# A change to a kernel

A Trainium2 kernel in raw Bass. Each change is traced through the code before it is run; then its result is given, and at the end why.

## The inputs

From the reference program:

~~~python
D_MODEL = 1024
BATCH = 1
SEQ = 2048
DEPTH = 2
DEC_BATCH = 8
DEC_SEQ = 8
PAST_LEN = 8192
PAGE_SIZE = 128
N_EVEN = (DEPTH + 1) // 2
N_ODD = DEPTH // 2
A_WIDTH = D_MODEL // 2
A_HEAD_DIM = 64
A_HEADS = A_WIDTH // A_HEAD_DIM
A_DECAY_RANK = 64
A_ICLR_RANK = 64
A_SHIFT_W = 3 * A_WIDTH + A_DECAY_RANK + A_ICLR_RANK
GN_EPS = 64e-5
B_WIDTH = D_MODEL // 2
CONV_W = 3
EVEN_IN_W = A_SHIFT_W + A_WIDTH + 4 * B_WIDTH
EVEN_MIX_W = A_WIDTH + B_WIDTH
C_GROUPS = ((128, 1), (512, 4), (2048, 16))
N_C_GROUPS = len(C_GROUPS)
C_HEADS = 8
C_HEAD_DIM = 64
C_WIDTH = C_HEADS * C_HEAD_DIM
C_QKV_W = 3 * N_C_GROUPS * C_WIDTH
ODD_IN_W = C_QKV_W + C_WIDTH
ATTN_BLOCK = 128
LN_EPS = 1e-5
DEEPNORM_ALPHA = (2 * DEPTH) ** 0.25
DEEPNORM_BETA = (8 * DEPTH) ** -0.25
kernel_name = 'hybrid_rwkv7_shortconv_dilated_swa_step'
_drawn_inputs = setup_inputs
def setup_inputs(seed: int = 0) -> dict:
    key = jax.random.key(seed)
    ks = jax.random.split(key, 32)
    nrm = lambda k, shape, s: jax.random.normal(k, shape, jnp.float32) * s
    kv_shape = lambda w: (N_ODD, DEC_BATCH, min(w, PAST_LEN), 2, C_HEADS, C_HEAD_DIM)
    return {
        'x_prompt': nrm(ks[0], (BATCH, SEQ, D_MODEL), 1.0),
        'x_sample': nrm(ks[1], (DEC_BATCH, DEC_SEQ, D_MODEL), 1.0),
        'state_rwkv': nrm(ks[2], (N_EVEN, DEC_BATCH, A_HEADS, A_HEAD_DIM, A_HEAD_DIM), 0.1),
        'state_shift': nrm(ks[3], (N_EVEN, DEC_BATCH, A_SHIFT_W), 1.0),
        'state_conv': nrm(ks[4], (N_EVEN, DEC_BATCH, CONV_W - 1, B_WIDTH), 1.0),
        'cache_kv_w128': nrm(ks[5], kv_shape(128), 1.0),
        'cache_kv_w512': nrm(ks[6], kv_shape(512), 1.0),
        'cache_kv_w2048': nrm(ks[7], kv_shape(2048), 1.0),
        'even_w_in': nrm(ks[8], (N_EVEN, D_MODEL, EVEN_IN_W), D_MODEL ** -0.5),
        'even_w_out': nrm(ks[9], (N_EVEN, EVEN_MIX_W, D_MODEL), EVEN_MIX_W ** -0.5 * DEEPNORM_BETA),
        'rwkv_mu': jax.random.uniform(ks[10], (N_EVEN, A_SHIFT_W), jnp.float32),
        'rwkv_w0': -1.0 + nrm(ks[11], (N_EVEN, A_WIDTH), 0.5),
        'rwkv_w2': nrm(ks[12], (N_EVEN, A_DECAY_RANK, A_WIDTH), 0.1),
        'rwkv_a0': nrm(ks[13], (N_EVEN, A_WIDTH), 0.1),
        'rwkv_a2': nrm(ks[14], (N_EVEN, A_ICLR_RANK, A_WIDTH), 0.1),
        'rwkv_k_k': 0.85 + nrm(ks[15], (N_EVEN, A_WIDTH), 0.02),
        'rwkv_k_a': 1.0 + nrm(ks[16], (N_EVEN, A_WIDTH), 0.02),
        'rwkv_r_k': nrm(ks[17], (N_EVEN, A_HEADS, A_HEAD_DIM), 0.1),
        'rwkv_gn_g': 1.0 + nrm(ks[18], (N_EVEN, A_WIDTH), 0.02),
        'rwkv_gn_b': nrm(ks[19], (N_EVEN, A_WIDTH), 0.02),
        'conv_w': nrm(ks[20], (N_EVEN, CONV_W, B_WIDTH), CONV_W ** -0.5),
        'odd_w_in': nrm(ks[21], (N_ODD, D_MODEL, ODD_IN_W), D_MODEL ** -0.5),
        'odd_w_out': nrm(ks[22], (N_ODD, C_WIDTH, D_MODEL), C_WIDTH ** -0.5 * DEEPNORM_BETA),
        'ln_g': 1.0 + nrm(ks[23], (DEPTH, D_MODEL), 0.02),
        'ln_b': nrm(ks[24], (DEPTH, D_MODEL), 0.02),
    }
def setup_inputs(seed=0):
    import zlib
    import numpy as np
    out = dict(_drawn_inputs(seed))
    spreads = {}
    factors = {}
    for name, (base, spread) in spreads.items():
        noise = np.random.default_rng([zlib.crc32(name.encode()), seed]).standard_normal(out[name].shape)
        drawn = base * np.exp(spread * noise) if base else spread * noise
        out[name] = __import__('jax').numpy.asarray(drawn.astype(out[name].dtype))
    for name, factor in factors.items():
        out[name] = (out[name] * factor).astype(out[name].dtype)
    return out
~~~

## The kernel

This version passes the check below. Parts that the changes do not touch are left out, as marked.

~~~python
import concourse.bass as bass
from concourse import mybir
from contextlib import ExitStack
FP32 = mybir.dt.float32
FP32R = mybir.dt.float32r
ALU = mybir.AluOpType
ACT = mybir.ActivationFunctionType
AX = mybir.AxisListType
P = 128
D = 1024
KD = D // P
SEQ = 2048
NPT = SEQ // P
DB, DT = 8, 8
NS = DB * DT
# ... lines 16 to 18 left out
H, HD = 8, 64
AW = H * HD
SHIFT_W = 3 * AW + 2 * HD
EVEN_W = SHIFT_W + AW + 4 * AW
NG = 3
ODD_W = 3 * NG * AW + AW
PAD = 2
R0, K0, V0, L0, ZA0, B0, C0, HH0, ZB0 = 0, AW, 2 * AW, 3 * AW, SHIFT_W, SHIFT_W + AW, SHIFT_W + 2 * AW, \
    SHIFT_W + 3 * AW, SHIFT_W + 4 * AW
SLOTS = 2
def each_tile(eng, body, tail=True):
# ... lines 30 to 34 left out
class Sems(dict):
    def __init__(self, nc, ctx, phase, names, own={}):
        self.nc, self.own = nc, own
        self.update(own)
        for n in names.split():
            self[n] = ctx.enter_context(nc.semaphore(f"{phase}_{n}"))
        ctx.callback(self.clear)
    def clear(self):
        with self.nc.Block() as block:
            @block.sync
            def _(sp):
                for n, sem in self.items():
                    if n not in self.own:
                        sp.sem_clear(sem)
def transpose_in(nc, x_prompt, x_sample, x_high, x_low, ident, p_pad, ps_pad, state_shift, state_conv, sw):
    with ExitStack() as ctx:
# ... lines 51 to 57 left out
        def _(pool):
# ... lines 59 to 65 left out
            for dst, src in ((p_pad[0:PAD, C0:C0 + 2 * AW], zeros[:, 0:2 * AW]), (p_pad[PAD - 1:PAD, 0:SHIFT_W], zeros[0:1, :]),
                             (ps_pad[:, 0:PAD, HH0:HH0 + AW], ones[:]), (ps_pad[:, 0:PAD, C0:HH0], state_conv),
                             (ps_pad[:, PAD - 1, 0:SHIFT_W], state_shift)):
                pool.dma_start(dst, src).then_inc(s["padded"], 16)
            pool.wait_ge(s["padded"], 16 * 5)
        @block.sync
        def _(sp):
            def load(t, b, u):
                sp.wait_ge(s["transposed"], t + 1)
                src = x_prompt[0, bass.ds(t * P, P), :] if u is not PAIRS else x_sample.rearrange("b t d -> (b t) d")
                rows = P if u is not PAIRS else NS
                sp.dma_start(xin[0:rows, b, :], src).then_inc(s[f"x_loaded{b}"], 16)
            each_tile(sp, load)
        @block.tensor
        def _(pe):
            pe.sem_inc(s["transposed"], SLOTS)
            pe.wait_ge(s["ident"], 1)
            def turn(t, b, u):
                rows = P if u is not PAIRS else NS
                pe.wait_ge(s[f"x_loaded{b}"], 16 * (u + 1))
                pe.wait_ge(s["split"], 2 * t + 2)
# ... lines 87 to 95 left out
        def _(dve):
            dve.sem_inc(s["split"], 2 * SLOTS)
            def low(t, b, u):
                for i, (src, high, dst) in enumerate(halves(t, b, P if u is not PAIRS else NS)):
                    dve.wait_ge(s["high"], 2 * t + i + 1)
                    nc.vector.tensor_tensor(dst, src, high.bitcast(FP32), ALU.subtract).then_inc(s["split"], 1)
            each_tile(dve, low)
        @block.scalar
        def _(act):
            def high(t, b, u):
                act.wait_ge(s["transposed"], t + 1 + SLOTS)
                for src, dst, _ in halves(t, b, P if u is not PAIRS else NS):
                    nc.scalar.copy(dst, src).then_inc(s["high"], 1)
            each_tile(act, high)
def project_in(nc, ph, x_high, x_low, w, cw, n_chunks, p_prompt, p_sample, sw, beside=None):
    NB = 4
    PER = NPT // NB
    with ExitStack() as ctx:
# ... lines 114 to 119 left out
        s = Sems(nc, ctx, ph, "one w_high w_split chunk_done tile_done even_out odd_out "
                              "stored0 stored1 stored2 stored3 stored4",
                 {f"w_loaded{b}": sw[f"{ph}_w_loaded{b}"] for b in range(SLOTS)})
        n_even, n_odd = NPT // 2 + 1, NPT // 2
        def each_chunk(eng, body):
            with eng.Fori(0, n_chunks // 2) as i:
# ... lines 126 to 129 left out
        def _(pool):
            def load(c, b, u):
                pool.wait_ge(s["w_split"], c + 1)
                pool.wait_ge(s["chunk_done"], c + 1)
                pool.dma_start(wc[:], w[:, bass.ds(c * cw, cw)].rearrange("(k p) n -> p k n", p=P))\
                    .then_inc(s[f"w_loaded{b}"], 16)
                pool.wait_ge(s[f"w_loaded{b}"], 16 * (u + 1))
                nc.gpsimd.tensor_tensor(w_high[:, b, :, :].rearrange("p k n -> p (k n)"), wc[:].rearrange("p k n -> p (k n)"),
                                        one[:].broadcast_to([P, KD * cw]), ALU.mult).then_inc(s["w_high"], 1)
                pool.wait_ge(s["w_high"], c + 1)
                nc.gpsimd.tensor_tensor(w_low[:, b, :, :], wc[:], w_high[:, b, :, :].bitcast(FP32), ALU.subtract)\
                    .then_inc(s["w_split"], 1)
# ... lines 142 to 144 left out
            each_chunk(pool, load)
        @block.tensor
        def _(pe):
            pe.sem_inc(s["chunk_done"], SLOTS)
            def chunk(c, b, u):
                pe.wait_ge(s["w_split"], c + 2)
                for t in range(NTILE):
                    bank, rows = (t % NB, P) if t < NPT else (NB, NS)
                    if t % 2 == 0:
                        pe.wait_ge(s["even_out"], c * n_even + 1 + (max(t - NB + 2, 0) // 2))
                    else:
                        pe.wait_ge(s["odd_out"], c * n_odd + 1 + (max(t - NB + 1, 0) // 2))
                    for k in range(KD):
                        for i, (x, y) in enumerate(((x_high, w_high), (x_high, w_low), (x_low, w_high))):
                            mm = nc.tensor.matmul(ps[bank][0:rows, 0:cw], x[:, k, t * P:t * P + rows], y[:, b, k, :],
                                                  start=(k == 0 and i == 0), stop=(k == KD - 1 and i == 2))
                    if t < NPT:
                        mm.then_inc(s["tile_done"], 1)
# ... lines 163 to 169 stand in the diff
                    beside(eng, u)
                for t in range(parity, NTILE, 2):
                    bank, rows = (t % NB, P) if t < NPT else (NB, NS)
                    if t < NPT:
                        eng.wait_ge(s["tile_done"], c * NPT + t + 1)
                        eng.wait_ge(s[f"stored{bank}"], 16 * (c * PER + t // NB) + 1)
                    else:
                        eng.wait_ge(s["chunk_done"], c + 1 + SLOTS)
                        eng.wait_ge(s[f"stored{bank}"], 16 * c + 1)
                    copy(stage[0:rows, bank, :], ps[bank][0:rows, 0:cw]).then_inc(out_sem, 1)
# ... lines 180 to 189 stand in the diff
                sp.sem_inc(s[f"stored{b}"], 1)
            def chunk(c, b, u):
                for t in range(NTILE):
                    bank, rows = (t % NB, P) if t < NPT else (NB, NS)
                    if t % 2 == 0:
                        sp.wait_ge(s["even_out"], c * n_even + t // 2 + 2)
                    else:
                        sp.wait_ge(s["odd_out"], c * n_odd + t // 2 + 2)
                    cols = bass.ds(c * cw, cw)
                    dst = p_prompt[t * P:t * P + rows, cols] if t < NPT else p_sample[:, :, cols]
                    sp.dma_start(dst, stage[0:rows, bank, :]).then_inc(s[f"stored{bank}"], 16)
            each_chunk(sp, chunk)
            for b in range(NB):
                sp.wait_ge(s[f"stored{b}"], 16 * n_chunks * PER + 1)
            sp.wait_ge(s[f"stored{NB}"], 16 * n_chunks + 1)
CHUNK = 64
NCH = P // CHUNK
HP = H // 2
# ... lines 208 to 217 left out
    before = same & (i[:, None] < i[None, :])
# ... lines 219 to 225 left out
class Chain:
    def __init__(self, eng, sem, per_tile):
        self.eng, self.sem, self.per_tile = eng, sem, per_tile
    def start(self, t, n=0):
        self.t, self.n = t, n
    def __call__(self, ins):
        self.n += 1
        ins.then_inc(self.sem, 1)
        self.eng.wait_ge(self.sem, self.t * self.per_tile + self.n)
# ... lines 235 to 244 left out
def even_mix(nc, ident, p_pad, ps_pad, consts, state_rwkv, rw, conv_w, y_prompt, y_sample, scan_in, scan_y,
             state_p_out, state_s_out, shift_p_out, shift_s_out, conv_p_out, conv_s_out, sw):
    mu, w0, w2, a0, a2, k_k, k_a, r_k, gn_g, gn_b = rw
    with ExitStack() as ctx:
        def sb(name, shape):
            return ctx.enter_context(nc.sbuf_tensor(f"em_{name}", shape, FP32))
# ... lines 251 to 272 left out
        AM = sb("AM", [P, H, 4, P])
# ... lines 274 to 292 left out
        sa = AM[:, 7, 0, 0:32]
# ... lines 294 to 315 left out
        def walk(eng, step, peeled=1):
# ... lines 317 to 328 left out
        def _(sp):
            row = lambda a: a.rearrange("(o n) -> o n", o=1)
            sp.wait_ge(s["zero"], 2)
            def load(t, b):
                n = rows_of(t)
                for dst, j, lo, hi in ((cur, 0, 0, EVEN_W), (ps, 1, 0, SHIFT_W)):
                    src = (ps_pad[:, PAD - j:PAD - j + DT, lo:hi] if n == NS else p_pad[bass.ds(t * P + PAD - j, P), lo:hi])
                    sp.dma_start(dst[0:n, b, :], src).then_inc(s[f"loaded{b}"], 16)
            def load_ch(t):
                n = rows_of(t)
                for dst, j in ((ch1, 1), (ch2, 2)):
                    src = ps_pad[:, PAD - j:PAD - j + DT, C0:ZB0] if n == NS else p_pad[bass.ds(t * P + PAD - j, P), C0:ZB0]
                    sp.dma_start(dst[0:n, :], src).then_inc(s["ch_loaded"], 16)
            def store(t, b):
                sp.wait_ge(s["gated"], t + 1)
                n = rows_of(t)
                dst = y_sample if n == NS else y_prompt[bass.ds(t * P, P), :]
                sp.dma_start(dst, yout[0:n, b, :]).then_inc(s["stored"], 16)
            load(0, 0)
            load_ch(0)
            for dst, src in ((mu_b[:], row(mu)), *[(par[:, j, :], row(a)) for j, a in
                             enumerate((w0, a0, k_k, k_a, r_k.rearrange("h d -> (h d)"), gn_g, gn_b,
                                        conv_w[0], conv_w[1], conv_w[2]))]):
                sp.dma_start(dst, src.broadcast_to([P, src.shape[1]])).then_inc(s["cst"], 16)
# ... lines 353 to 355 left out
            sp.sem_inc(s["stored"], 32)
# ... lines 357 to 378 left out
            sp.wait_ge(s["stored"], 16 * (NTILE + 2))
            sp.wait_ge(s["state_out"], 16 * STATE_OUTS)
        @block.gpsimd
        def _(pool):
            g = nc.gpsimd
            ch_s, ch_c, ch_f = (Chain(pool, s[f"pool_{c}"], n) for c, n in (("s", 2), ("c", 11), ("f", 2)))
            g.memset(w2a2[:].rearrange("p a n -> p (a n)"), 0.0).then_inc(s["zero"], 1)
            g.memset(ZR[:].rearrange("p a b c d -> p (a b c d)"), 0.0).then_inc(s["zero"], 1)
            g.memset(half[:], -0.5).then_inc(s["half"], 1)
            pool.wait_ge(s["half"], 1)
            pool.wait_ge(s["zero"], 2)
            pool.wait_ge(s["cst"], 16 * CSTS)
            def shift(t, b, u):
# ... lines 392 to 401 left out
                g.tensor_tensor(x[:, 0:V0], x[:, 0:V0], c[:, 0:V0], ALU.add).then_inc(s["shifted"], 1)
# ... lines 403 to 408 left out
            def conv(t, b):
# ... lines 410 to 426 left out
                pool.wait_ge(s["stored"], 16 * (t + 1))
# ... lines 428 to 461 left out
            def step(t, b, u):
# ... lines 463 to 469 left out
                if isinstance(t, int) and t == NPT - 2:
                    pool.dma_start(conv_p_out, u0[P - 2:P, :]).then_inc(s["conv_out"], 16)
                    pool.wait_ge(s["conv_out"], 16)
            walk(pool, step)
            for q in range(DB):
                pool.dma_start(conv_s_out[q], u0[DT * q + DT - 2:DT * q + DT, :]).then_inc(s["conv_s_out"], 16)
# ... lines 476 to 483 left out
            pool.wait_ge(s["conv_s_out"], 16 * DB)
        @block.vector
        def _(dve):
# ... lines 487 to 491 left out
            def prep_k(t, b):
# ... lines 493 to 495 left out
                v.tensor_tensor(kk[0:n], ps[0:n, b, K0:V0], par[0:n, KK, :], ALU.mult).then_inc(s["kk"], 1)
# ... lines 497 to 506 left out
            def prep_kp(t, b):
                n = rows_of(t)
                k, a = ps[0:n, b, K0:V0], wa[0:n, AW:]
                dve.wait_ge(s["tanh"], t + 1)
# ... lines 511 to 516 left out
            def prep_ld(t):
                n = rows_of(t)
                dve.wait_ge(s["tanh"], t + 1)
# ... lines 520 to 914 left out
def project_out(nc, ph, ident, y_prompt, y_sample, width, w, x_prompt, x_sample, ln_g, ln_b, out_prompt, out_sample, xT=None):
    KW = width // P
    HALF = D // 2
    with ExitStack() as ctx:
        def sb(name, shape):
            return ctx.enter_context(nc.sbuf_tensor(f"{ph}_{name}", shape, FP32))
# ... lines 921 to 935 left out
        def _(sp):
# ... lines 937 to 940 left out
            def load_x(t, b, last=False):
                sp.wait_ge(s["stored"], 16 * (t + 1))
# ... lines 943 to 946 left out
            def store(t, b, last=False):
                sp.wait_ge(s["normed"], t + 1)
                dst = out_sample if last else out_prompt[bass.ds(t * P, P), :]
                sp.dma_start(dst, res[0:rows(last), b, :]).then_inc(s["stored"], 16)
            sp.sem_inc(s["stored"], 16 * SLOTS)
# ... lines 952 to 954 left out
            for dst, a in ((g_b, ln_g), (b_b, ln_b)):
                sp.dma_start(dst[:], a.rearrange("(o n) -> o n", o=1).broadcast_to([P, D])).then_inc(s["w"], 16)
# ... lines 957 to 968 left out
            sp.wait_ge(s["stored"], 16 * (NTILE + 2))
# ... lines 970 to 1062 left out
        def _(act):
            def tile(t, b, u, last=False):
# ... lines 1065 to 1067 left out
                for j in range(KW // 4):
                    nc.scalar.copy(yT[:, 4 * j:4 * j + 4, 0:n], bank[j][:].rearrange("p (k t) -> p k t", t=P)[:, :, 0:n])\
                        .then_inc(s[f"yT{j}"], 1)
            def behind(t, b, last=False):
                if xT is not None:
                    act.wait_ge(s["x_T"], t + 1 + SLOTS)
                    for src, high, _ in halves(t, rows(last)):
                        nc.scalar.copy(high, src).then_inc(s["x_high"], 1)
# ... lines 1076 to 1094 left out
SCALE = HD ** -0.5
NEG = -1e30
ST_W = AW + 2 * H
# ... lines 1098 to 1102 left out
def window_attention(nc, ident, p1, mask_in, stats_out, sw, beside):
    VS = 4
    HEADS = ((0, 1), (2, 3), (4, 5), (6, 7))
    with ExitStack() as ctx:
        def sb(name, shape):
            return ctx.enter_context(nc.sbuf_tensor(f"wa_{name}", shape, FP32))
        mask = sb("mask", [P, 2 * P])
        q_in, k_in = sb("q", [P, SLOTS, AW]), sb("k", [P, SLOTS, AW])
        v_in = sb("v", [P, VS, AW])
        qT = sb("qT", [P, SLOTS, 2, HP, P])
        kT = sb("kT", [P, VS, HP, P])
        sm = sb("sm", [P, 2, H, 2 * P])
# ... lines 1115 to 1128 stand in the diff
                for j in range(4):
                    step(n0 + j, j, u, has[j], before if j == 0 else has[j - 1], *rows(j))
            G0, G1, G2 = NPT // 4, 4, 4
            yes, no = True, False
            four(0, 0, lambda j: (j * P, 1), (no, yes, yes, yes), None)
            with eng.Fori(1, G0) as i:
                four(4 * i, i, lambda j: (i * 4 * P + j * P, 1), (yes,) * 4, yes)
            with eng.Fori(0, G1) as i:
                four(4 * i + NPT, i + G0, lambda j: (i + j * 4 * P, 4), (no, yes, yes, yes), yes)
            four(2 * NPT, G0 + G1, lambda j: (j, 16), (no,) * 4, yes)
            with eng.Fori(1, G2 - 1) as i:
# ... lines 1140 to 1142 left out
        def more(n):
            return not (isinstance(n, int) and n == 3 * NPT - 1)
        @block.sync
        def _(sp):
# ... lines 1147 to 1154 left out
            def load(n, j, u, has, before, row, d):
                g = DIL.index(d)
                b = j % 2
                if before is not None:
                    if not isinstance(n, int) or n >= 2:
                        sp.wait_ge(s["k_T"], n - 1)
                for a, c in ((q_in, 0), (k_in, NG * AW)):
                    sp.dma_start(a[:, b, :], rows(p1, j, row, d, c + g * AW, c + (g + 1) * AW)).then_inc(s[f"loadqk{b}"], 16)
                if not isinstance(n, int) or n >= VS:
                    sp.wait_ge(s["values"], n - VS + 2)
                sp.dma_start(v_in[:, j, :], rows(p1, j, row, d, 2 * NG * AW + g * AW, 2 * NG * AW + (g + 1) * AW))\
                    .then_inc(s[f"loadv{j}"], 16)
            walk(sp, load, lambda n: None)
        @block.tensor
        def _(pe):
            mm, tr = nc.tensor.matmul, nc.tensor.transpose
            pe.wait_ge(s["mask"], 16)
            pe.wait_ge(s["zero"], 1)
# ... lines 1173 to 1185 left out
            def scores(n, j, has, before, i):
# ... lines 1187 to 1190 left out
                if before is not None:
                    pe.wait_ge(s["sm"], H * (n - 1) + 2 * i + 2)
# ... lines 1193 to 1197 left out
                m.then_inc(s["scores"], 1)
            def turn_e(n, j, has, i):
                pe.wait_ge(s["ex"], H * n + 2 * i + 2)
# ... lines 1201 to 1219 left out
            def step(n, j, u, has, before, row, d):
# ... lines 1221 to 1225 left out
                for i in range(len(HEADS)):
# ... lines 1227 to 1230 left out
                    scores(n, j, has, before, i)
# ... lines 1232 to 1243 left out
        def copy_qT(eng, copy, n, j, e):
            r = slice(HD * e, HD * e + HD)
            eng.wait_ge(s["q_T"], n + 1)
            copy(qT[r, j % 2, e, :, :].rearrange("p a b -> p (a b)"), b_qk[r]).then_inc(s[f"qT{e}"], 1)
        def copy_eT(eng, copy, n, j, has, i):
            eng.wait_ge(s[f"e_T{i % 2}"], 2 * n + i // 2 + 1)
            if i < 2:
                if not (isinstance(n, int) and n == 0):
                    eng.wait_ge(s["values"], n)
            src = b_e[i % 2][:].rearrange("p (q c t) -> p q c t", q=2, c=2)
            dst = eT[:, i % 2, :, :].rearrange("p q (c t) -> p q c t", c=2)
            lo = 0 if has else 1
            copy(dst[:, :, lo:, :], src[:, :, lo:, :]).then_inc(s[f"eT{i % 2}"], 1)
        @block.vector
        def _(dve):
            v = nc.vector
            dve.wait_ge(s["mask"], 16)
            dve.wait_ge(s["zero"], 1)
# ... lines 1262 to 1264 left out
            def scores(n, j, u, has, i):
                lo = 0 if has else P
                dve.wait_ge(s["scores"], 4 * n + i + 1)
                v.memset(spare[:, i:i + 1], 0.0)
                for q, h in enumerate(HEADS[i]):
                    v.tensor_tensor_reduce(out=sm[:, j % 2, h, lo:], in0=b_s[i][:, q * 2 * P + lo:(q + 1) * 2 * P],
# ... lines 1271 to 1280 stand in the diff
                    copy_kT(0, 0)
                if more(n):
                    copy_qT(dve, v.tensor_copy, n + 1, (j + 1) % 4, 0)
                for i in range(len(HEADS)):
                    if before is not None and i % 2 == 0:
                        copy_eT(dve, v.tensor_copy, n - 1, (j - 1) % 4, before, i)
                    scores(n, j, u, has, i)
# ... lines 1288 to 1292 left out
            walk(dve, step, last)
        @block.scalar
        def _(act):
            a = nc.scalar
            beside(act)
            act.wait_ge(s["zero"], 1)
            def exps(n, j, has, i):
# ... lines 1300 to 1310 stand in the diff
                if more(n):
                    copy_qT(act, a.copy, n + 1, (j + 1) % 4, 1)
                for i in range(len(HEADS)):
                    if before is not None and i % 2:
                        copy_eT(act, a.copy, n - 1, (j - 1) % 4, before, i)
                        if i == 3:
                            copy_out(n - 1, (j - 1) % 4)
                    exps(n, j, has, i)
            def last(n):
                for i in (1, 3):
                    copy_eT(act, a.copy, n - 1, 3, False, i)
                copy_out(n - 1, 3)
            walk(act, step, last)
        @block.gpsimd
        def _(pool):
            nc.gpsimd.memset(qT[:].rearrange("p a b c d -> p (a b c d)"), 0.0).then_inc(s["zero"], 1)
            def store(n, j, u, has, before, row, d):
                g = DIL.index(d)
                pool.wait_ge(s["out"], n + 1)
                if d == 1:
                    dst = stats_out[bass.ds(row, P), g, :]
                elif d == 4:
                    dst = stats_out[j * 4 * P:(j + 1) * 4 * P, g, :].rearrange("(i d) n -> d i n", d=d)
# ... lines 1334 to 1343 stand in the diff
        def sb(name, shape):
            return ctx.enter_context(nc.sbuf_tensor(f"mw_{name}", shape, FP32))
        st = sb("st", [P, SLOTS, NG, ST_W])
        z, tz, zh, gate = sb("z", [P, SLOTS, AW]), sb("tz", [P, AW]), sb("zh", [P, AW]), sb("gate", [P, AW])
        low = sb("low", [P, H])
        w, wd = sb("w", [P, NG, H]), sb("wd", [P, NG, H])
        den = sb("den", [P, H])
        part, o = sb("part", [P, AW]), sb("o", [P, SLOTS, AW])
        s = Sems(nc, ctx, "mw", "loaded0 loaded1 tanh gate diff weights merged gated stored read dve pool")
        block = ctx.enter_context(nc.Block())
        @block.sync
        def _(sp):
            def load(t, b, last=False):
                if last:
                    sp.dma_start(o[0:NS, b, :], o_sample).then_inc(s[f"loaded{b}"], 16)
                    sp.dma_start(z[0:NS, b, :], p1_sample[:, :, Z0:].rearrange("b t n -> (b t) n")).then_inc(s[f"loaded{b}"], 16)
                else:
                    sp.dma_start(st[:, b, :, :], stats[bass.ds(t * P, P), :, :]).then_inc(s[f"loaded{b}"], 16)
                    sp.dma_start(z[:, b, :], p1[bass.ds(t * P, P), Z0:]).then_inc(s[f"loaded{b}"], 16)
            def store(t, b, last=False):
                sp.wait_ge(s["gated"], t + 1)
                if last:
                    sp.dma_start(y_sample, o[0:NS, b, :]).then_inc(s["stored"], 16)
                else:
                    sp.dma_start(y_prompt[bass.ds(t * P, P), :], o[:, b, :]).then_inc(s["stored"], 16)
            sp.sem_inc(s["stored"], 32)
            for b in range(SLOTS):
# ... lines 1371 to 1378 stand in the diff
            store(NPT - 1, 1)
            store(NPT, 0, last=True)
            sp.wait_ge(s["stored"], 16 * (NTILE + 2))
        @block.scalar
        def _(act):
            def gate_in(t, b, u):
                n = NS if u is PAIRS else P
# ... lines 1386 to 1388 left out
                nc.scalar.activation(tz[0:n], z[0:n, b, :], ACT.Tanh, scale=0.5).then_inc(s["tanh"], 1)
            def tile(t, b, u):
                gate_in(t, b, u)
                act.wait_ge(s["diff"], t + 1)
                nc.scalar.activation(w[:], w[:], ACT.Exp, scale=-1.0).then_inc(s["weights"], 1)
# ... lines 1394 to 1396 left out
        def _(dve):
            v = nc.vector
            ch = Chain(dve, s["dve"], 10)
            def tile(t, b, u):
# ... lines 1401 to 1413 left out
                dve.wait_ge(s["stored"], 16 * (t + 1))
                for g in range(NG):
                    dst = part if g else o[:, b, :]
                    m = v.tensor_tensor(heads(dst if not g else part[:]), heads(x[:, g, 0:AW]), over(w[:, g, :], HD), ALU.mult)
                    if g < 2:
                        ch(m)
                    else:
                        m.then_inc(s["read"], 1)
                        dve.wait_ge(s["read"], t + 1)
# ... lines 1423 to 1429 left out
        def _(pool):
# ... lines 1431 to 1433 left out
            def tile(t, b, u):
# ... lines 1435 to 1437 left out
                pool.wait_ge(s["tanh"], t + 1)
# ... lines 1439 to 1464 left out
def sample_attention(nc, ident, p1s, caches, old_mask, new_mask, own_in, o_out):
    R = H * DT
# ... lines 1467 to 1469 left out
    COLS = NQ * QW + NEW_W
    N_OLD = 13
    with ExitStack() as ctx:
        def sb(name, shape):
            return ctx.enter_context(nc.sbuf_tensor(f"sa_{name}", shape, FP32))
# ... lines 1475 to 1482 left out
        nm = sb("nm", [R, SLOTS, NEW_W])
        sm, ex = sb("sm", [R, COLS]), sb("ex", [R, COLS])
        mx, neg, den, rden = sb("mx", [R, 4]), sb("neg", [R, 1]), sb("den", [R, 1]), sb("rden", [R, 1])
        spare = sb("spare", [R, 1])
        ET = sb("ET", [P, 16, R])
        own = sb("own", [P, AW + DT])
# ... lines 1489 to 1495 stand in the diff
        def walk(eng, step, finish):
            step(0, 0, 0)
            step(1, 1, 0)
            with eng.Fori(1, DB // 2) as i:
                for slot in range(2):
                    step(2 * i + slot, slot, i)
            finish()
        def first(b):
            return isinstance(b, int) and b == 0
        @block.sync
        def _(sp):
# ... lines 1507 to 1510 left out
            sp.wait_ge(s["zero"], 3)
# ... lines 1512 to 1520 left out
            def load(b, slot, u):
                for (lo, hi), src in zip(((0, 4), (4, 12), (12, 13)), rows(b, 0)):
                    sp.dma_start(K[:, slot, lo:hi, :], src).then_inc(s[f"K{slot}"], 16)
                sp.dma_start(nm[:, slot, :], new_mask[bass.ds(b, 1), :, :].rearrange("o r n -> (o r) n")).then_inc(s[f"nm{slot}"], 16)
            def load_v(b, slot):
                for (lo, hi), src in zip(((0, 4), (4, 12), (12, 13)), rows(b, 1)):
                    sp.dma_start(V[:, slot, lo:hi, :], src).then_inc(s[f"V{slot}"], 16)
            sp.wait_ge(s["q_done"], 2 * NG)
# ... lines 1529 to 1531 left out
            for b in range(2):
                load(b, b, 0)
                load_v(b, b)
            with sp.Fori(0, DB // 2 - 1) as i:
                for slot in range(2):
                    sp.wait_ge(s["zero"], 3)
                    sp.wait_ge(s["sm"], 4 * (2 * i + slot + 1))
                    load(2 * i + slot + 2, slot, i + 1)
# ... lines 1540 to 1542 left out
        def _(pool):
            nc.gpsimd.memset(Qall[:].rearrange("p a b -> p (a b)"), 0.0).then_inc(s["zero"], 1)
            nc.gpsimd.memset(Vn[:].rearrange("p a b -> p (a b)"), 0.0).then_inc(s["zero"], 1)
            nc.gpsimd.memset(ET[:].rearrange("p a b -> p (a b)"), 0.0).then_inc(s["zero"], 1)
            pool.wait_ge(s["zero"], 3)
            def own(b, slot, u):
                pool.wait_ge(s["scores"], 4 * b + 1)
                nc.gpsimd.tensor_copy(Q[:].rearrange("p g h r -> p (g h r)"),
                                      Qall[:, bass.ds(b, 1), :].rearrange("p o n -> p (o n)")).then_inc(s["q_copied"], 1)
            pool.wait_ge(s["q_done"], 2 * NG)
# ... lines 1553 to 1556 left out
        def _(pe):
            mm, tr = nc.tensor.matmul, nc.tensor.transpose
            pe.wait_ge(s["in"], 16 * (2 * NG + 2))
            for g in range(NG):
                for p in range(HP):
                    m = tr(bank[g][:, p * NS:(p + 1) * NS], kqn[:, g, p * P:(p + 1) * P], ident[0:NS, 0:NS])
                m.then_inc(s["q_T"], 1)
            pe.wait_ge(s["in"], 16 * (3 * NG + 2))
            for g in range(NG):
                for p in range(HP):
                    m = tr(bank[4 + g][:, p * NS:(p + 1) * NS], kqn[:, g, p * P:(p + 1) * P], ident[0:NS, 0:NS])
                m.then_inc(s["kn_T"], 1)
            pe.wait_ge(s["q_done"], 2 * NG)
            pe.wait_ge(s["kn_done"], NG)
            pe.sem_inc(s["scores"], 1)
            def turn_e(b, half):
                pe.wait_ge(s["zero"], 3)
# ... lines 1574 to 1593 left out
            def select(b):
                pe.wait_ge(s["zero"], 3)
# ... lines 1596 to 1603 left out
            def sequence(b, slot, u):
                pe.wait_ge(s[f"K{slot}"], 48 * (u + 1))
                pe.wait_ge(s["q_copied"], b + 1)
                def score(q):
                    g = 1 if q == 0 else 2 if q < NQ else 0
                    pe.wait_ge(s["kt0"], 4 * b + q + 2)
                    pe.wait_ge(s["kt1"], 4 * b + q + 2)
                    width = QW if q < NQ else P
                    o = bank[4 + q % 2]
                    if q >= 2:
                        pe.wait_ge(s["sm"], 4 * b + q - 1)
                    elif not first(b):
                        pe.wait_ge(s["sm"], 4 * b)
# ... lines 1617 to 1625 left out
                    m.then_inc(s["scores"], 1)
                for q in range(NQ + 1):
                    n = 4 if q < NQ else 1
                    pe.wait_ge(s["kt0"], 4 * b + q + 1)
                    pe.wait_ge(s["kt1"], 4 * b + q + 1)
# ... lines 1631 to 1633 left out
                    m.then_inc(s["K_T"] if q < NQ else s["k_read"], 1)
# ... lines 1635 to 1639 left out
                if not first(b):
                    pe.wait_ge(s["sm"], 4 * b + 3)
                    values(b - 1, 1 - slot, u if slot else u - 1)
            walk(pe, sequence, finish)
        def copy_kt(eng, copy, b, j):
            for q in range(NQ + 1):
                width = QW if q < NQ else P
                if q < NQ:
                    eng.wait_ge(s["K_T"], NQ * b + q + 1)
                else:
                    eng.wait_ge(s["k_read"], b + 1)
                eng.wait_ge(s["scores"], 4 * b + q + 1)
# ... lines 1652 to 1656 left out
        def _(dve):
            v = nc.vector
            dve.wait_ge(s["zero"], 3)
            dve.wait_ge(s["in"], 16 * (2 * NG + 2))
            for g in range(NG):
                dve.wait_ge(s["q_T"], g + 1)
                for e in range(2):
                    for p in range(HP):
                        h = 2 * p + e
                        dst = Qall[HD * e:HD * e + HD].rearrange("p b (g h r) -> p g h b r", g=NG, h=HP)[:, g, p, :, h * DT:(h + 1) * DT]
                        m = v.tensor_copy(dst, bank[g][HD * e:HD * e + HD, p * NS:(p + 1) * NS].rearrange("p (b t) -> p b t", t=DT))
                    m.then_inc(s["q_done"], 1)
            dve.sem_inc(s["kt0"], 1)
            def weights(b):
                dve.wait_ge(s["ex"], b + 1)
                v.reciprocal(rden[:], den[:]).then_inc(s["rden"], 1)
                dve.wait_ge(s["rden"], b + 1)
                v.tensor_scalar(ex[:], ex[:], rden[:], None, ALU.mult).then_inc(s["scaled"], 1)
# ... lines 1675 to 1682 left out
            def out(b, slot, u):
                dve.wait_ge(s["selected"], b + 1)
                dve.wait_ge(s[f"stored{slot}"], 16 * (u + 1))
                v.tensor_copy(y[:, slot, :], bank[7][0:DT, :]).then_inc(s["out"], 1)
            def sequence(b, slot, u):
                copies = copy_kt(dve, v.tensor_copy, b, 0)
                for q in range(NQ + 1):
# ... lines 1690 to 1694 left out
                    dve.wait_ge(s["scores"], 4 * b + q + 2)
# ... lines 1696 to 1700 left out
                    v.tensor_tensor_reduce(out=sm[:, q * QW:q * QW + width], in0=bank[4 + q % 2][0:R, 0:width], in1=mask,
                                           scale=SCALE, scalar=NEG, op0=ALU.add, op1=ALU.max,
                                           accum_out=mx[:, q:q + 1]).then_inc(s["sm"], 1)
                    if q == 0 and not (isinstance(b, int) and b < 2):
                        out(b - 2, slot, u - 1)
                dve.wait_ge(s["sm"], 4 * b + 4)
                v.tensor_reduce(neg[:], mx[:], AX.X, ALU.max, negate=True).then_inc(s["max"], 1)
# ... lines 1708 to 1717 left out
        def _(act):
            a = nc.scalar
            for g in range(NG):
                act.wait_ge(s["kn_T"], g + 1)
                a.copy(KnT[:, g, :, :].rearrange("p h r -> p (h r)"), bank[4 + g][:, 0:HP * NS]).then_inc(s["kn_done"], 1)
            act.sem_inc(s["kt1"], 1)
            act.wait_ge(s["zero"], 3)
            def copy_e(b):
# ... lines 1726 to 1729 left out
                a.copy(ET[0:NS, 13:16, :].rearrange("p a b -> p (a b)"), bank[7][0:NS, 5 * R:]).then_inc(s["e1"], 1)
            def sequence(b, slot, u):
                for q in copy_kt(act, a.copy, b, 1):
                    if q == 1 and not (isinstance(b, int) and b < 2):
# ... lines 1734 to 1737 left out
                a.activation(ex[:], sm[:], ACT.Exp, bias=neg[:], scale=1.0, accum_out=den[:]).then_inc(s["ex"], 1)
            def store(b, slot):
                act.wait_ge(s["out"], b + 1)
                act.dma_start(o_out[bass.ds(b * DT, DT), :], y[:, slot, :]).then_inc(s[f"stored{slot}"], 16)
# ... lines 1742 to 1745 left out
            for slot in range(SLOTS):
                act.sem_inc(s[f"stored{slot}"], 16)
            walk(act, sequence, finish)
            for slot in range(SLOTS):
                act.wait_ge(s[f"stored{slot}"], 16 * (1 + DB // 2))
ARGS = ("x_prompt x_sample state_rwkv state_shift state_conv cache_kv_w128 cache_kv_w512 cache_kv_w2048 "
        "even_w_in even_w_out rwkv_mu rwkv_w0 rwkv_w2 rwkv_a0 rwkv_a2 rwkv_k_k rwkv_k_a rwkv_r_k rwkv_gn_g "
        "rwkv_gn_b conv_w odd_w_in odd_w_out ln_g ln_b").split()
# ... lines 1754 to 1763 left out
def decoder_step(nc, a, o, c):
# ... lines 1765 to 1770 left out
    stats, o1s = scratch("stats", SEQ, NG, ST_W), scratch("o1s", NS, AW)
    y1, y1s = scratch("y1", SEQ, AW), scratch("y1s", NS, AW)
    caches = [a[f"cache_kv_w{w}"][0] for w in WINDOWS]
    kv_s = [o[f"kv{w}_sample"][0] for w in WINDOWS]
    kv_p = [o[f"kv{w}_prompt"][0, 0] for w in WINDOWS]
    PIECES = 8
# ... lines 1777 to 1783 stand in the diff
                rows = (w - DT) // PIECES
                lo = piece * rows
                eng.dma_start(out[:, bass.ds(lo, rows)].rearrange("b r k h d -> b r (k h d)"),
                                  cache[:, bass.ds(lo + DT, rows)].rearrange("b r k h d -> b r (k h d)"))\
                       .then_inc(kv_stored, 16)
        def new_keys(eng):
            for g, w in enumerate(WINDOWS):
                for kv in range(2):
                    cols = slice(((1 + kv) * NG + g) * AW, ((1 + kv) * NG + g + 1) * AW)
                    eng.dma_start(kv_p[g][:, kv].rearrange("r h d -> r (h d)"), p1[SEQ - w:, cols]).then_inc(kv_stored, 16)
                    eng.dma_start(kv_s[g][:, w - DT:, kv].rearrange("b r h d -> b r (h d)"), p1s[:, :, cols])\
                       .then_inc(kv_stored, 16)
        KV_STORES = NG * PIECES + 4 * NG
        with nc.sbuf_tensor("x_high", [P, KD, NTOK], FP32R) as x_high, nc.sbuf_tensor("x_low", [P, KD, NTOK], FP32R) as x_low:
            transpose_in(nc, a["x_prompt"], a["x_sample"], x_high, x_low, ident, p_pad, ps_pad, a["state_shift"][0], a["state_conv"][0], sw)
            project_in(nc, "ei", x_high, x_low, a["even_w_in"][0], EVEN_W // 16, 16, p_pad[PAD:], ps_pad[:, PAD:], sw, shift_caches)
        rw = [a[f"rwkv_{n}"][0] for n in "mu w0 w2 a0 a2 k_k k_a r_k gn_g gn_b".split()]
        even_mix(nc, ident, p_pad, ps_pad, c["rwkv"], a["state_rwkv"][0], rw, a["conv_w"][0], y0, y0s, scan_in, scan_y,
                 o["rwkv_prompt"][0, 0], o["rwkv_sample"][0], o["shift_prompt"][0], o["shift_sample"][0],
                 o["conv_prompt"][0, 0], o["conv_sample"][0], sw)
        with nc.sbuf_tensor("x1_high", [P, KD, NTOK], FP32R) as x1_high, nc.sbuf_tensor("x1_low", [P, KD, NTOK], FP32R) as x1_low:
            project_out(nc, "eo", ident, y0, y0s, EVEN_MIX, a["even_w_out"][0], a["x_prompt"][0],
                        a["x_sample"].rearrange("b t d -> (b t) d"), a["ln_g"][0], a["ln_b"][0], x1, x1s, (x1_high, x1_low))
            project_in(nc, "oi", x1_high, x1_low, a["odd_w_in"][0], ODD_W // 16, 16, p1, p1s, sw)
        window_attention(nc, ident, p1, c["window"], stats, sw, new_keys)
# ... lines 1809 to 1832 left out
~~~

## The check

Each version is built for the chip and then run in the instruction-level simulator with its race detector on. The run must end, and the outputs must be finite and agree with the reference within bounds. A version can fail by a data race, a semaphore race, a deadlock, NaN or inf, wrong values, a read of memory that it has not written, or a refusal by the build. The simulator fills memory that was never written with NaN and refuses most reads of bytes that still belong to an earlier tile. The race detector takes semaphore waits and drains, with what follows from them, as order. Queue order serves between TensorE's matmuls and transposes, except in the row-tile case below; on another engine it does not order a compute instruction's write after an earlier compute instruction's read, whatever the distance. It also counts as data races, when nothing orders them, two engines on one PSUM bank and 32-partition quadrant, reads included; two matmuls from different row tiles of one tiling mode into one bank and quadrant; and two Pool instructions in which different Q7 cores both read or both write the same 16 partitions, the cores being counted from each operand's start partition. A wait on an engine's compute instruction covers its earlier compute instructions. Most reads of SBUF or PSUM bytes last written under another tensor's name are refused, padding included.

## Change 1, to the kernel above

~~~diff
--- before.py
+++ after.py
@@ -163,7 +163,7 @@
                     else:
                         mm.then_inc(s["chunk_done"], 1)
             each_chunk(pe, chunk)
-        def copy_out(eng, copy, parity, n_mine, out_sem):
+        def copy_out(eng, copy, parity, out_sem):
             eng.sem_inc(out_sem, 1)
             def chunk(c, b, u):
                 if parity and b == 0 and beside:
@@ -180,10 +180,10 @@
             each_chunk(eng, chunk)
         @block.vector
         def _(dve):
-            copy_out(dve, nc.vector.tensor_copy, 0, n_even, s["even_out"])
+            copy_out(dve, nc.vector.tensor_copy, 0, s["even_out"])
         @block.scalar
         def _(act):
-            copy_out(act, nc.scalar.copy, 1, n_odd, s["odd_out"])
+            copy_out(act, nc.scalar.copy, 1, s["odd_out"])
         @block.sync
         def _(sp):
             for b in range(NB + 1):
@@ -1115,14 +1115,14 @@
         ex = sb("ex", [P, 2, H, 2 * P])
         mx, spare = sb("mx", [P, H]), sb("spare", [P, len(HEADS)])
         eT = sb("eT", [P, 2, 2, 2 * P])
-        out = sb("out", [P, SLOTS, ST_W])
+        out = sb("out", [P, VS, ST_W])
         b_qk = ctx.enter_context(nc.psum_tensor("wa_qk", [P, 512], FP32))
         b_o = ctx.enter_context(nc.psum_tensor("wa_o", [P, 512], FP32))
         b_s = [ctx.enter_context(nc.psum_tensor(f"wa_s{i}", [P, 512], FP32)) for i in range(4)]
         b_e = [ctx.enter_context(nc.psum_tensor(f"wa_e{i}", [P, 512], FP32)) for i in range(2)]
         s = Sems(nc, ctx, "wa", "mask zero q_T k_T qT0 qT1 kT scores sm negmax ex e_T0 e_T1 eT0 eT1 values out "
                                 "dve act loadqk0 loadqk1 loadv0 loadv1 loadv2 loadv3",
-                 {f"stored{b}": sw[f"out_stored{b}"] for b in range(SLOTS)})
+                 {f"stored{b}": sw[f"out_stored{b}"] for b in range(VS)})
         block = ctx.enter_context(nc.Block())
         def walk(eng, step, last):
             def four(n0, u, rows, has, before):
@@ -1271,10 +1271,10 @@
                                            in1=mask[:, lo:], scale=SCALE, scalar=NEG, op0=ALU.add, op1=ALU.max,
                                            accum_out=mx[:, h:h + 1]).then_inc(s["sm"], 1)
                 dve.wait_ge(s["sm"], H * n + 2 * i + 2)
-                if i == 0 and (not isinstance(n, int) or n >= 2):
-                    dve.wait_ge(s[f"stored{j % 2}"], 16 * (2 * u + j // 2))
+                if i == 0 and (not isinstance(n, int) or n >= VS):
+                    dve.wait_ge(s[f"stored{j}"], 16 * u)
                 h = HEADS[i][0]
-                v.tensor_scalar(out[:, j % 2, AW + h:AW + h + 2], mx[:, h:h + 2], -1.0, None, ALU.mult).then_inc(s["negmax"], 1)
+                v.tensor_scalar(out[:, j, AW + h:AW + h + 2], mx[:, h:h + 2], -1.0, None, ALU.mult).then_inc(s["negmax"], 1)
             def step(n, j, u, has, before, row, d):
                 if before is None:
                     copy_qT(dve, v.tensor_copy, 0, 0, 0)
@@ -1300,11 +1300,11 @@
                 lo = 0 if has else P
                 act.wait_ge(s["negmax"], 4 * n + i + 1)
                 for h in HEADS[i]:
-                    a.activation(ex[:, j % 2, h, lo:], sm[:, j % 2, h, lo:], ACT.Exp, bias=out[:, j % 2, AW + h:AW + h + 1],
-                                 scale=1.0, accum_out=out[:, j % 2, AW + H + h:AW + H + h + 1]).then_inc(s["ex"], 1)
+                    a.activation(ex[:, j % 2, h, lo:], sm[:, j % 2, h, lo:], ACT.Exp, bias=out[:, j, AW + h:AW + h + 1],
+                                 scale=1.0, accum_out=out[:, j, AW + H + h:AW + H + h + 1]).then_inc(s["ex"], 1)
             def copy_out(n, j):
                 act.wait_ge(s["values"], n + 1)
-                a.copy(out[:, j % 2, 0:AW], b_o[:]).then_inc(s["out"], 1)
+                a.copy(out[:, j, 0:AW], b_o[:]).then_inc(s["out"], 1)
             def step(n, j, u, has, before, row, d):
                 if before is None:
                     copy_qT(act, a.copy, 0, 0, 1)
@@ -1334,10 +1334,10 @@
                     dst = dst[bass.ds(row - j * 4 * P, 1)].rearrange("o i n -> (o i) n")
                 else:
                     dst = stats_out[:, g, :].rearrange("(i d) n -> d i n", d=d)[bass.ds(row, 1)].rearrange("o i n -> (o i) n")
-                pool.dma_start(dst, out[:, j % 2, :]).then_inc(s[f"stored{j % 2}"], 16)
+                pool.dma_start(dst, out[:, j, :]).then_inc(s[f"stored{j}"], 16)
             walk(pool, store, lambda n: None)
-            for b in range(2):
-                pool.wait_ge(s[f"stored{b}"], 16 * 3 * NPT // 2)
+            for b in range(VS):
+                pool.wait_ge(s[f"stored{b}"], 16 * 3 * NPT // VS)
 def merge_windows(nc, stats, p1, p1_sample, o_sample, y_prompt, y_sample):
     Z0 = C_QKV
     with ExitStack() as ctx:
@@ -1371,8 +1371,11 @@
                 load(b, b)
             with sp.Fori(0, PAIRS - 1) as i:
                 for b in range(SLOTS):
+                    sp.wait_ge(s["read"], 2 * i + b + 1)
+                    sp.wait_ge(s["tanh"], 2 * i + b + 1)
+                    load(2 * i + b + SLOTS, b)
+                    sp.wait_ge(s["stored"], 16 * (2 * i + b + 2))
                     store(2 * i + b, b)
-                    load(2 * i + b + SLOTS, b)
             store(NPT - 2, 0)
             sp.wait_ge(s["stored"], 16 * (NPT - 1 + 2))
             load(NPT, 0, last=True)
@@ -1489,7 +1492,7 @@
         prod = sb("prod", [P, AW])
         y = sb("y", [DT, SLOTS, AW])
         bank = [ctx.enter_context(nc.psum_tensor(f"sa_b{i}", [P, 512], FP32)) for i in range(8)]
-        s = Sems(nc, ctx, "sa", "in zero q_T q_done kn_T kn_done ready K0 K1 V0 V1 nm0 nm1 K_T kt0 kt1 q_copied scores sm "
+        s = Sems(nc, ctx, "sa", "in zero q_T q_done kn_T kn_done K0 K1 V0 V1 nm0 nm1 K_T kt0 kt1 q_copied scores sm "
                                 "max ex rden scaled e_T e0 e1 masked selected out stored0 stored1 act values k_read")
         block = ctx.enter_context(nc.Block())
         c0, c1, c2 = caches
@@ -1777,7 +1780,8 @@
     with ExitStack() as ctx:
         ident = ctx.enter_context(nc.sbuf_tensor("ident", [P, P], FP32))
         sw = {n: ctx.enter_context(nc.semaphore(n)) for n in
-              "padded ei_w_loaded0 ei_w_loaded1 oi_w_loaded0 oi_w_loaded1 conv_out conv_s_out out_stored0 out_stored1".split()}
+              "padded ei_w_loaded0 ei_w_loaded1 oi_w_loaded0 oi_w_loaded1 conv_out conv_s_out "
+              "out_stored0 out_stored1 out_stored2 out_stored3".split()}
         kv_stored = ctx.enter_context(nc.semaphore("kv_stored"))
         def shift_caches(eng, piece):
             for w, cache, out in zip(WINDOWS, caches, kv_s):
~~~

### Trace

1. The hunks in order.
 - `copy_out` in `project_in` loses the parameter `n_mine`, and both callers lose the argument.
 - `window_attention`: `out` grows from 2 slots to `VS` = 4, and `stored0..3` come from `sw`.
 - DVE waits on `stored{j}` at `16 * u` for n >= 4 and writes negmax into slot j.
 - ACT's bias, accumulator and `copy_out` use slot j.
 - Pool's store uses slot j and `stored{j}`, with a new final wait.
 - `merge_windows`: SP loads before it stores, with waits on `read`, `tanh` and `stored`.
 - `sample_attention` drops the name `ready`.
 - `sw` gains `out_stored2` and `out_stored3`.

2. Is `n_mine` still used? The body from the new signature through `copy(stage[0:rows, bank, :], ...)` is printed. It uses `c * NPT`, `c * PER` and `out_sem`, never `n_mine`. The two call sites pass four arguments. This is only a cleanup.

3. Space and legality of the new `out`. ST_W is 512 + 16 = 528, so four slots take 8448 bytes per partition against 4224 before. The large tiles here are mask 1 KiB, q and k 8, v 8, qT 8, kT 8, sm 16, ex 16 and eT 4, about 69 KiB in all. The x1 buffers have been released by then, so the room is ample. The operands stay FP32 in SBUF on the same engines and partitions.

4. Slot counts for `stored{j}`. `four` calls `step(n0 + j, j, u, ...)`, so each slot is stored once per u.
 - u = 0: n is 0..3 as ints, so no wait. Each sem ends at 16.
 - u = 1 (first Fori trip, n not an int): DVE waits for 16, the store of n - 4.
 - u = 4 (first trip of the dilation-4 loop, n = 16..19): the wait is 64, and four stores (u = 0..3) have been issued.
 - u = 8: n0 = 32 is an int and >= 4. The wait is 128, matching eight stores.
 - Last group, u = 11: the wait is 176, matching eleven stores.
 The final wait is `16 * 3 * NPT // VS` = 768 // 4 = 192 = 16 * 12. The 48 steps over four slots give 12 stores each. The lines of the last loop are left out, but 48 steps need four groups after u = 8 inclusive.

5. Can different increments meet one `stored{j}` wait? A second DMA on this sem is issued only after `pool.wait_ge(s["out"], n + 1)`. That follows ACT's copy of step n, which follows negmax of n, which follows DVE's wait for the previous store. One DMA is in flight per sem, so partial increments cannot mix.

6. Are all writes of slot j behind that wait? DVE waits at i == 0 before its first `tensor_scalar` into `out`. ACT's accumulator writes follow `act.wait_ge(s["negmax"], 4 * n + i + 1)`. `copy_out(n, j)` comes later on ACT. The deferred calls use `(j - 1) % 4`, which gives 3 when j = 0, the slot of the preceding group's last step; `last` passes 3. Pool's DMA waits on `out`, which covers ACT's earlier accumulators and, through negmax, DVE's columns.

7. Did the old wait for the store of n - 2 protect another buffer? `sm[:, j % 2]` is still two deep and was read by ACT at n - 2. The `tensor_tensor_reduce` for i = 0 already stood before the removed wait, so it needed another guard: `scores` of step n. PE turns the exponentials of n - 2 no later than step n - 1, and `turn_e` waits on `ex` at `H * n + 2 * i + 2`. Later `scores` increments of step n therefore cover ACT's reads of `sm` and PE's reads of `ex[:, j % 2]`. The exact placement of `turn_e` in PE's step is left out, but DVE's and ACT's `copy_eT(n - 1, ...)` for every i inside step n fixes the pipeline at one step behind. `mx` is reused after one step; `scores` of step n covers DVE's reads of it at n - 1 through `ex` and `negmax`, and a wait for n - 2 never covered all of n - 1. Nothing printed depended on the longer wait.

8. Merge loop, first trip: i = 0, b = 0. Step t = 0 waits for `read` >= 1 and `tanh` >= 1, loads tile 2 into slot 0, waits for `stored` >= 32, then store(0) waits for `gated` >= 1. The initial `sp.sem_inc(s["stored"], 32)` meets the third. For t = 1 the wait is 48, which is store(0) complete. At t = 6 it is 128 = 32 + 96, six stores complete. The last t is 13 (PAIRS = 8): it loads tile 15, waits for 240 = 32 + 208, and stores 13. Stores no longer overlap inside the loop.

9. Can the new order deadlock? `read` for tile t needs DVE past `dve.wait_ge(s["stored"], 16 * (t + 1))`, which needs stores through t - 2. SP issued those before the load of t + 2. DVE's `weights` comes from ACT behind `gate_in` of tile t and `diff` of tile t. `tanh` for t needs tile t loaded, DVE's `diff` of t - 1, and gate use of earlier tiles. No printed wait needs store(t) before `read` of t, so there is no cycle.

10. Does the early load overwrite live data? In `st[:, b]` the last wide read is the g = 2 multiply, which increments `read`. Waiting for it covers DVE's earlier reads of the slot. `z[:, b]` is read by the tanh activation. Who produces `zh` is left out. If ACT writes it in the lines before the activation, waiting on `tanh` covers it. If Pool reads `z`, the new load would be loose, since `gated` no longer stands before it. The printed tiles hold no constant for Pool to multiply by, while Pool elsewhere scales through broadcast constant tiles such as `one`. The printed lines show no Pool read of `z`.

11. Do the loaded semaphores mix? Tile t + 2 adds 32 to `loaded{b}` only after DVE and ACT have consumed tile t, so their waits are already behind. The last-tile load follows store(14), whose `gated` wait covers all users, and the wait for 16 * 17 = 272 frees `o[:, 0]`. The epilogue is unchanged, and its store(14) may still overlap store(13). DVE's threshold for tile 15 is 256 = 32 + 14 * 16. Before the change, each loop trip allowed that overlap and the check accepted it; the new loop only narrows it.

12. Names: `sw[f"out_stored{b}"]` exists for b = 0..3, as the concatenated string has a space before `out_stored0`. `ready` is absent from the printed lines of `sample_attention`; whether a left-out line names it is not shown. Two more semaphores are small against the 256 on the core (the Trainium skill, Key Constraints), of which some are reserved.

13. Weighing: all counts match, and no shown line loses its guard. The riskiest new access is the load into `z[:, b]` and `st[:, b]` ahead of `gated`. It is closed by `sp.wait_ge(s["tanh"], ...)` and `sp.wait_ge(s["read"], ...)`, with a hidden Pool read of `z` as the residual risk of a data race. The forecast is a pass.

Verdict before the run: it passes the check (chance of passing: 80 in 100).

### Result

The version failed with a semaphore race.

~~~text
SemaphoreRace: DVE (I-15203) waits for semaphore $177 mw_stored >= 256, which can be met by SP (I-15050) (incremented it to 256) and also by SP (I-15054) (incremented it to 272): on hardware the wait may pass after either.
~~~

## Trying a fix

`mw_stored` starts at 32 and store t raises it to 48 + 16 * t, so 256 is store(13) and 272 is store(14), both issued by SP. DVE's wait for 256 is `16 * (t + 1)` at t = 15. The loop waits for `16 * (t + 2)` before each store, but `store(NPT - 2, 0)` has only `gated` >= 15 before it. Both stores can be in flight, and part of store(14)'s 16 can fill a count still missing from store(13). The change moved load(15) ahead of store(13), so that load no longer stands between them; likely it had supplied the old order. The repair must order store(14) after store(13) completes. Waiting for `16 * NPT` = 256 on SP continues the loop's rule. The next store already follows the wait for 272.

~~~diff
--- before.py
+++ after.py
@@ -1377,4 +1377,5 @@
                     sp.wait_ge(s["stored"], 16 * (2 * i + b + 2))
                     store(2 * i + b, b)
+            sp.wait_ge(s["stored"], 16 * NPT)
             store(NPT - 2, 0)
             sp.wait_ge(s["stored"], 16 * (NPT - 1 + 2))
~~~

SP now issues store(14) only after store(13) has brought `stored` to 256, so the increment to 272 follows everything DVE's wait counted. Store(13) is already issued, so the wait cannot deadlock, and no count or buffer changes. Store(15) follows the wait for 272, and the final 304 counts all seventeen stores. A hidden read of `z` on Pool, or a left-out wait for the last tile, remains a small risk. Chance of passing: 88 in 100.

The patched version passed the check.

The run confirms the cure on the tail: SP now holds store(14) back until store(13) is complete, though the patched version was not run on a chip. It gives up only the overlap of those two stores and keeps the load-first loop. That the earlier position of load(15) had supplied the old order rests on left-out wait lines, and the run does not test it. The try's "must" is stricter than the rule: ordering store(14) after DVE's wait at t = 15 would also make its increment safe for that wait. No other printed place needs the same mend.

## Why change 1 failed

By the check's rule, an uncounted increment is safe if ordered after the wait or after the counted increments; store(14) had neither. By the DMA page a DMA's increment lands only after every earlier write from that SDMA engine, and load(15) came after store(13) on SP's queue, so DVE's wait for load(15) likely protected these lines before.

A chip could be harmed. The Trainium skill's DMA page says increments sharing a semaphore can mix, so DVE may overwrite `o[:, 1, :]` while store(13) reads it (not run).

The trace in hindsight. Step 11 went wrong. It named the exact place, "its store(14) may still overlap store(13)", and computed DVE's threshold of 256, then closed with "the check accepted it; the new loop only narrows it". It assumed that the old order left the same freedom. Comparing the two loop bodies would have shown that `store(2 * i + b, b)` used to precede the load, so what a wait on that load covered had changed. Inside the loop the new wait makes up for this; in the tail no such wait stood before store(14).

Step 5 asked whether increments could mix for the attention stores; the same question was never finished for `stored` in `merge_windows`. Step 8's count of 240 at t = 13 was right, and it showed that the loop's last wait proves only store(12). Step 10's argument from missing constant tiles that Pool does not read `z` was a guess, not a closure. Step 13's "no shown line loses its guard" was false: DVE's printed wait on `stored` lost, at t = 15, the order that kept store(14) from helping to meet it.

To carry over. When a change moves a DMA load ahead of a store on one queue, check which waits on the load had covered that store, and recount a shared completion semaphore at the loop's exit, where the new in-loop wait no longer stands before the next store.
